# A change to a kernel

A Trainium2 kernel in raw Bass. Each change is traced through the code before it is run; then its result is given, and at the end why.

## The inputs

From the reference program:

~~~python
D_MODEL = 1024
BATCH = 1
SEQ = 1024
DEPTH = 1
CHUNK = 64
N_MEM = 256
RMS_EPS = 1e-6
NEG_INF = -1e30
D_FF = 2816
ML_HEADS = 4
ML_DV = D_MODEL // 8
ML_DQK = ML_DV // 2
ML_V_W = ML_HEADS * ML_DV
ML_QK_W = ML_HEADS * ML_DQK
CONV_W = 4
SW_QHEADS = 8
SW_KVHEADS = 2
SW_DH = 64
SW_Q_W = SW_QHEADS * SW_DH
SW_KV_W = SW_KVHEADS * SW_DH
WINDOW = 128
WIN_CHUNKS = WINDOW // CHUNK
ROPE_THETA = 500000.0
ROT_DIM = SW_DH // 4
MX_HEADS = 4
MX_DH = 128
MX_W = MX_HEADS * MX_DH
N_BRANCH = 3
IN_SIZES = (ML_QK_W, ML_QK_W, ML_V_W, ML_HEADS, ML_HEADS, ML_V_W,
            SW_Q_W, SW_KV_W, SW_KV_W, MX_W, N_BRANCH * D_MODEL)
IN_TOTAL = int(sum(IN_SIZES))
IN_SPLITS = [int(s) for s in np.cumsum(IN_SIZES)[:-1]]
kernel_name = "hybrid_mlstm_swa_memattn_macaron"
~~~

The reference program's inputs, by name, type and shape:

~~~text
x: float32 [1, 1024, 1024]
mem: float32 [1, 256, 1024]
positions: int32 [1, 1024]
ffn1_norm: float32 [1, 1024]
ffn1_w_in: float32 [1, 1024, 5632]
ffn1_w_out: float32 [1, 2816, 1024]
mix_norm: float32 [1, 1024]
mem_norm: float32 [1, 1024]
w_in: float32 [1, 1024, 5896]
b_gate: float32 [1, 3072]
ml_conv_q: float32 [1, 4, 256]
ml_conv_k: float32 [1, 4, 256]
ml_b_i: float32 [1, 4]
ml_b_f: float32 [1, 4]
ml_out_norm: float32 [1, 512]
sw_q_norm: float32 [1, 64]
sw_k_norm: float32 [1, 64]
sw_sinks: float32 [1, 8]
mx_w_kv: float32 [1, 1024, 1024]
mx_q_norm: float32 [1, 128]
mx_k_norm: float32 [1, 128]
w_br_ml: float32 [1, 512, 1024]
w_br_sw: float32 [1, 512, 1024]
w_br_mx: float32 [1, 512, 1024]
w_out: float32 [1, 1024, 1024]
ffn2_norm: float32 [1, 1024]
ffn2_w_in: float32 [1, 1024, 5632]
ffn2_w_out: float32 [1, 2816, 1024]
~~~

## The kernel

This version passes the check below. Parts that the changes do not touch are left out, as marked.

~~~python
import math
from contextlib import ExitStack
import numpy as np
import concourse.bass as bass
from concourse import mybir
F32 = mybir.dt.float32
F32R = mybir.dt.float32r
I32 = mybir.dt.int32
ALU = mybir.AluOpType
ACT = mybir.ActivationFunctionType
AX = mybir.AxisListType
P = 128
D = 1024
KD = D // P
T = 1024
HT = T // 2
# ... lines 17 to 19 left out
NMEM = 256
NG = 24
NT = T // P
MLH = 4
SWH = 8
MXH = 4
EPS = 1e-6
NEG = -1e30
WIN = 192
B_FFN1 = 0
# ... lines 30 to 39 stand in the diff
for _n, _w in (("ffn1", KD), ("mix", KD), ("ffn2", KD), ("mem", KD), ("bgate", NG), ("convq", 8),
               ("convk", 8), ("mlnorm", 4), ("swq", 1), ("swk", 1), ("mxq", 1), ("mxk", 1),
               ("sink", SWH), ("bi", 1), ("bf", 1), ("inv", 1), ("eps", 1)):
    COLS[_n] = (sum(w for _, w in COLS.values()), _w)
NCOL = sum(w for _, w in COLS.values())
C_ID, C_ONE, C_BLK, C_PERM, C_MASK = (P * i for i in range(5))
# ... lines 46 to 52 left out
def build(nc, xT, memT, pos, wts, cols_d, const_d, sel_d, out):
    with ExitStack() as top:
        sem_names = []
        def sem(name):
            sem_names.append(name)
            return top.enter_context(nc.semaphore(name))
        def era(side):
            st = ExitStack()
            def sb(name, shape, dt=F32):
                return st.enter_context(nc.sbuf_tensor(name, shape, dt, side=side))
# ... lines 63 to 65 left out
        base, sb = era("left")
# ... lines 67 to 70 left out
        cols = sb("cols", [P, NCOL])
# ... lines 72 to 75 left out
        ident = cst[:, C_ID:C_ID + P]
        ones = cst[:, C_ONE:C_ONE + P]
        blk64 = cst[:, C_BLK:C_BLK + P]
        perm = cst[:, C_PERM:C_PERM + P]
        mask = cst[:, C_MASK:C_MASK + P]
        blk2 = cst[:, C_BLK2:C_BLK2 + 2]
        eh, sb = era("left")
        h_hi = sb("h_hi", [P, KD, T], F32R)
        h_lo = sb("h_lo", [P, KD, T], F32R)
        em_, sb = era("left")
# ... lines 86 to 92 left out
        e1, sb = era("right")
        x1 = sb("x1", [P, KD, T])
# ... lines 95 to 97 left out
        ey, sb = era("right")
        y_c = sb("y_c", [P, 4, T])
        y_b = sb("y_b", [P, 4, T])
        m1, sb = era("right")
        kv_all = sb("kv_all", [P, 2, 64 + T])
        rope_c = sb("rope_c", [P, T])
        rope_s = sb("rope_s", [P, T])
        ck = sb("ck", [P, MXH, NMEM])
        cv = sb("cv", [P, 2, 4 * P])
        rq = sb("rq", [P, NT, 12])
        p_mx = sb("p_mx", [P, MXH, NMEM])
        pt_mx = sb("pt_mx", [P, 2 * MXH, P])
        p_sw = sb("p_sw", [P, SWH, P])
        pt_sw = sb("pt_sw", [P, SWH, P])
        q_mx = sb("q_mx", [P, 4, P])
        q_sw = sb("q_sw", [P, 4, P])
        q_rot = sb("q_rot", [P, 4, P])
        q_tmp = sb("q_tmp", [P, 4, P])
        kv_st = sb("kv_st", [P, 2, WIN])
        v_win = sb("v_win", [P, 2, P])
        gst1 = [sb(f"gst1_{i}", [P, HT]) for i in range(2)]
        gains = sb("gains", [P, 2])
        rq_st = sb("rq_st", [P, 12])
        m_mx, nb_mx, sum_mx, ri_mx = (sb(n, [P, MXH]) for n in ("m_mx", "nb_mx", "sum_mx", "ri_mx"))
        m_sw, nb_sw, sum_sw, ri_sw, es_in, es = (sb(n, [P, SWH]) for n in ("m_sw", "nb_sw", "sum_sw", "ri_sw", "es_in", "es"))
        negrow = sb("negrow", [1, 2 * P])
# ... lines 124 to 126 left out
        m2, sb = era("right")
        y_a = sb("y_a", [P, 4, T])
        m2b, sb = era("right")
        ml_q = sb("ml_q", [P, 2, T])
# ... lines 131 to 140 stand in the diff
        m2e, sb = era("right")
        sel = sb("sel", [4, 6 * P])
        ks = sb("ks", [P, MLH, P])
# ... lines 144 to 158 stand in the diff
        ex, sb = era("left")
        x2 = sb("x2", [P, KD, T])
        eyh, sb = era("left")
# ... lines 162 to 165 left out
        eg, sb = era("right")
# ... lines 167 to 173 left out
        e2, sb = era("left")
# ... lines 175 to 179 left out
        bank = [top.enter_context(nc.psum_tensor(f"bank{i}", [P, HT], F32)) for i in range(4)]
        wide = [top.enter_context(nc.psum_tensor(f"wide{i}", [P, 2 * HT], F32)) for i in range(2)]
        bank += [wide[i // 2][:, (i % 2) * HT:(i % 2 + 1) * HT] for i in range(4)]
        bank = [b if i >= 4 else b[:, :] for i, b in enumerate(bank)]
        raw_loaded = [sem(f"raw_loaded{i}") for i in range(2)]
        w_hi_ready = sem("w_hi_ready")
# ... lines 186 to 192 stand in the diff
        mem_sq, mem_acc, mem_sum, mem_rms, mem_rstd, mem_h, mem_hi, mem_ready = (
            sem(n) for n in ("mem_sq", "mem_acc", "mem_sum", "mem_rms", "mem_rstd", "mem_h", "mem_hi", "mem_ready"))
# ... lines 195 to 214 left out
        def done(j):
            return j + 2
        def prev(j):
            return j + 1
# ... lines 219 to 226 left out
        gate_full, gate_done = sem("gate_full"), sem("gate_done")
# ... lines 228 to 230 left out
            "q_mx_ready", "q_sw_ready", "kv_ready", "rq_tile", "s1_done", "mx_max", "mx_bias", "rope_t", "rope_x",
# ... lines 232 to 234 left out
        sw_small = sem("sw_small")
        ml_small, row_init = sem("ml_small"), sem("row_init")
        y_split, yh_ready, m_full, m_prod, gated = (sem(n) for n in ("y_split", "yh_ready", "m_full", "m_prod", "gated"))
# ... lines 238 to 257 stand in the diff
            act.wait_ge(gate_done, g * 2 + (t + 3))
            act.dma_start(gate_scr[bass.ds(g, 1), :, half(t)].rearrange("a p n -> p (a n)"), gst[t][:, :]
                          ).then_inc(gate_stored[t], 16)
        sqs = [p_sw[:, :, :].rearrange("p a b -> p (a b)"), pt_sw[:, :, :].rearrange("p a b -> p (a b)")]
        p_mxf = p_mx[:, :, :].rearrange("p a b -> p (a b)")
        pt_mxf = pt_mx[:, :, :].rearrange("p a b -> p (a b)")
        ckf = ck[:, :, :].rearrange("p a b -> p (a b)")
        w0, w1 = wide[0][:, :], wide[1][:, :]
        k_raw = kv_all[:, 0, 64:64 + T]
        def tile_of(ap, j):
            return ap[:, :, bass.ds(j * P, P)]
        def mix1_pe(pe, feature_group, first_blocks):
# ... lines 270 to 323 left out
            pe.wait_ge(ck_ready, 1)
# ... lines 325 to 385 stand in the diff
            act.dma_start(pos_i, pos).then_inc(pos_in, 16)
# ... lines 387 to 413 left out
            for s in (mx_exp, sw_exp, v_win_ready, mx_pt, sw_pt, y_c_done, y_b_done):
                act.sem_inc(s, 1)
# ... lines 416 to 455 stand in the diff
                ins.then_inc(own, 1)
# ... lines 457 to 519 left out
            dve.scalar_tensor_tensor(ckf, ckf, gains[:, 1:2], sqs[0], ALU.mult, ALU.mult).then_inc(ck_ready, 1)
            dve.wait_ge(rq_ready, 1)
            for s in (q_mx_ready, q_sw_ready, kv_ready, rq_tile, mx_max, mx_bias, rope_t, rope_x, q_rot_ready, mx_rinv,
# ... lines 523 to 574 stand in the diff
        (ml_staged, v_staged, b_rows, b_kqv, qd_ready, e_arg, e_exp, e_masked, sc_ready, em_copied, kv_tok, wv_done,
         numden, c_upd, num_copied, den_abs, num_sq, c_new, dn_ready, d2_ready, ms_done, t_ready, t_ok, t_root,
         t_inv, y_norm, y_a_done) = [lsem(n) for n in (
# ... lines 578 to 581 left out
        sqn = wvx[:, 2:4, :].rearrange("p a b -> p (a b)")
        zrow, irow, lrow, mrow = cpad[0][0:4, 0:T], cpad[1][0:4, 0:T], cacc[0:4, :], reset[:, :]
# ... lines 584 to 590 stand in the diff
                pe.wait_ge(split_ready, n + 1)
                for t in range(2):
# ... lines 593 to 595 left out
                    else:
# ... lines 597 to 611 stand in the diff
                        pe.matmul(bank[2][:, h * P:(h + 1) * P], sel[:, h * P:(h + 1) * P], rws[:, 0, :], start=True, stop=True)
                    pe.wait_ge(em_copied, prev(j))
                    for h in range(MLH):
# ... lines 615 to 623 stand in the diff
                        pe.matmul(bank[5][:, h * P:(h + 1) * P], ks[:, h, :], ml_q[:, h // 2, bass.ds(j * P, P)], start=True, stop=True)
                    pe.wait_ge(t_ready, prev(j))
# ... lines 626 to 628 left out
                    pe.wait_ge(den_abs, prev(j))
# ... lines 630 to 636 stand in the diff
                    pe.matmul(bank[7], ones, ml_e[:, :, :].rearrange("p a b -> p (a b)"), start=True, stop=False, skip_group_check=True)
                    for h in range(MLH):
# ... lines 639 to 645 left out
                    pe.wait_ge(wv_done, done(j))
                    for h in range(MLH):
                        r = 64 * (h % 2)
# ... lines 649 to 660 stand in the diff
                act.activation((ml_q if f < 2 else ml_k)[:, f % 2, :], cacc[:, :], ACT.Silu).then_inc(ml_silu, 1)
# ... lines 662 to 667 left out
            act.activation(lrow, lrow, ACT.Ln, bias=ones[0:4, 0:1]).then_inc(row_ln, 1)
            act.wait_ge(row_step, 3)
            act.activation(rows[64:68, :], mrow, ACT.Exp, scale=-1.0).then_inc(row_exp, 1)
# ... lines 671 to 677 stand in the diff
                    if t == 0:
                        act.wait_ge(p_full, 10 + f + 1)
                    else:
                        act.wait_ge(block_done, B_MIX2 + f + 1)
# ... lines 682 to 697 stand in the diff
                    act.activation(ef, ef, ACT.Exp).then_inc(e_exp, 1)
                    act.wait_ge(b_kqv, done(j))
                    for o in range(2):
# ... lines 701 to 721 stand in the diff
            for k, (where, value) in enumerate(inits):
# ... lines 723 to 775 left out
            for i in range(4):
                dve.wait_ge(o_free, 2 * i + 2)
                dve.tensor_scalar(y_a[:, i, :], y_a[:, i, :], col("mlnorm", i), None, ALU.mult).then_inc(y_a_gain, 1)
# ... lines 779 to 808 stand in the diff
                                      ).then_inc(e_masked, 1)
                    dve.wait_ge(e_masked, done(j))
# ... lines 811 to 818 stand in the diff
                        ins = dve.scalar_tensor_tensor(c_st[r:r + 64, h, :], c_st[r:r + 64, h, :], dec[r:r + 64, pr:pr + 1],
                                                       bank[5][r:r + 64, pr * 2 * P:(pr + 1) * 2 * P], ALU.mult, ALU.add)
                    ins.then_inc(c_new, 1)
                    dve.wait_ge(den_abs, done(j))
# ... lines 823 to 837 stand in the diff
            return B_MERGE + b if p == 0 else B_MERGE + 3 + 5 * (p - 1) + (b if b < 2 else 4)
# ... lines 839 to 928 left out
        def _(sp):
# ... lines 930 to 933 left out
            def load_gate(g, m, uses):
                if uses:
                    sp.wait_ge(gated, uses)
                elif g == "c0":
                    sp.wait_ge(y_split, 12)
# ... lines 939 to 946 stand in the diff
            sp.dma_start(memx[:, :, :], memT).then_inc(mem_in, 16)
            with sp.Fori(1, B_MIX1 // 2 + 1) as i:
# ... lines 949 to 1093 left out
        def _(act):
            def norm(i, x, f, hi):
                order = NORM_ORDER[i]
                def squares(first, end):
# ... lines 1098 to 1104 stand in the diff
                            dst = f["rs"][:, t, :]
# ... lines 1106 to 1111 left out
                def root(t):
                    act.wait_ge(sum_ready, 2 * i + t + 1)
                    act.activation(norm_s[:, t, :], norm_bank[t][:, 0:4], ACT.Sqrt, bias=col("eps"), scale=1.0 / D).then_inc(rms_ready, 1)
# ... lines 1115 to 1179 left out
        def _(dve):
            def norm(i, x, f, hi, lo, gain, outs=None):
# ... lines 1182 to 1201 left out
                def scale(t, k):
# ... lines 1203 to 1209 left out
                def split_h(t, k):
                    n = 16 * i + 8 * t + k
                    dve.wait_ge(h_hi_ready, n + 1)
                    dve.tensor_tensor(lo[:, k, half(t)], f["hf"][:, k % 2, :], hi[:, k, half(t)], ALU.subtract).then_inc(h_ready, 1)
                if i == 0:
                    for o in range(16):
# ... lines 1216 to 1223 stand in the diff
                        outs(o, o + 1)
# ... lines 1225 to 1323 left out
def weight_stream(w):
# ... lines 1325 to 1330 left out
    def ffn(w_in, w_out):
        blocks = []
# ... lines 1333 to 1343 left out
    gate = [feature(gates, g) for g in range(NG)]
# ... lines 1345 to 1354 stand in the diff
    for p in range(4):
# ... lines 1356 to 1388 left out
    cst, sel = constants()
# ... lines 1390 to 1406 left out
~~~

## The check

Each version is built for the chip and then run in the instruction-level simulator with its race detector on. The run must end, and the outputs must be finite and agree with the reference within bounds. A version can fail by a data race, a semaphore race, a deadlock, NaN or inf, wrong values, a read of memory that it has not written, or a refusal by the build. The simulator fills memory that was never written with NaN and refuses most reads of bytes that still belong to an earlier tile. The race detector takes semaphore waits and drains, with what follows from them, as order. Queue order serves between TensorE's matmuls and transposes, except in the row-tile case below; on another engine it does not order a compute instruction's write after an earlier compute instruction's read, whatever the distance. It also counts as data races, when nothing orders them, two engines on one PSUM bank and 32-partition quadrant, reads included; two matmuls from different row tiles of one tiling mode into one bank and quadrant; and two Pool instructions in which different Q7 cores both read or both write the same 16 partitions, the cores being counted from each operand's start partition. A wait on an engine's compute instruction covers its earlier compute instructions. Most reads of SBUF or PSUM bytes last written under another tensor's name are refused, padding included.

## Change 1, to the kernel above

~~~diff
--- before.py
+++ after.py
@@ -30,10 +30,11 @@
 B_MIX1 = B_FFN1 + 6 * NPAIR
 N_MIX1 = 18
 B_GATE1 = B_MIX1 + N_MIX1
-B_MIX2 = B_GATE1 + 16
+GATES1 = 12
+B_MIX2 = B_GATE1 + GATES1
 N_MIX2 = 13
 B_GATE2 = B_MIX2 + N_MIX2
-B_MERGE = B_GATE2 + 8
+B_MERGE = B_GATE2 + NG - GATES1
 B_FFN2 = B_MERGE + 20
 NB = B_FFN2 + 6 * NPAIR
 COLS = {}
@@ -131,10 +132,11 @@
         ml_k = sb("ml_k", [P, 2, T])
         ml_v = sb("ml_v", [P, 4, T])
         rows = sb("rows", [68, T])
-        cw = sb("cw", [36, T])
+        cwt = sb("cwt", [P, NT, 8])
         m2d, sb = era("right")
         cpad = [sb(f"cpad{i}", [P, 3 + T]) for i in range(2)]
         cacc = sb("cacc", [P, T])
+        cw = sb("cw", [36, T])
         reset = sb("reset", [4, T])
         mst = sb("mst", [4, NT])
         m2d.close()
@@ -144,15 +146,16 @@
         ktok = sb("ktok", [P, MLH, 64])
         vs = sb("vs", [P, 4, P])
         qd = sb("qd", [P, 2, P])
-        rws = sb("rws", [4, 5, P])
-        cwt = sb("cwt", [P, 8])
+        rws = sb("rws", [4, 3, P])
         dec = sb("dec", [P, 2])
+        cw_st = sb("cw_st", [P, 8])
         ml_e = sb("ml_e", [P, 4, P])
         em_sb = sb("em_sb", [P, 4 * P])
+        t_sb = sb("t_sb", [P, 4 * P])
         wvx = sb("wvx", [P, 4, 2 * P])
         num_sb = sb("num_sb", [P, 4 * P])
         c_st = sb("c_st", [P, MLH, 2 * P])
-        gst2 = [sb("gst2", [P, HT])] * 2
+        gst2 = [sb(f"gst2_{i}", [P, HT]) for i in range(2)]
         m2e.close()
         m2b.close()
         eh.close()
@@ -186,7 +189,7 @@
         split_ready = sem("split_ready")
         block_done = sem("block_done")
         const_in, cols_in, mem_in, pos_in, sel_in = (sem(n) for n in ("const_in", "cols_in", "mem_in", "pos_in", "sel_in"))
-        x_in = [sem(f"x_in{i}") for i in range(KD)]
+        x_in = [sem(f"x_in{i}") for i in range(KD // 2)]
         x_saved, x_back, out_done = sem("x_saved"), sem("x_back"), sem("out_done")
         gate_stored = [sem(f"gate_stored{i}") for i in range(2)]
         gt_in = {g: sem(f"gt_in_{g}") for g in gt}
@@ -238,20 +241,22 @@
         waited = sem("waited")
         def apart(eng):
             eng.sem_inc(waited, 1)
+        STEP = 4
+        def gate_at(block0, gate0, i, u, k):
+            b, t = divmod(3 * u + k, 2)
+            return i * 6 + (block0 + b), (block0 + b) % 2, i * 6 + (gate0 + b), t
         def gate_group(pe, feature_group, n, slot, g, t):
             if t == 0:
                 pe.wait_ge(split_ready, n + 1)
             pe.wait_ge(gate_done, g * 2 + (t + 1))
             mm = feature_group(bank[t], slot, h_hi, h_lo, half(t))
             mm.then_inc(block_done if t else gate_full, 1)
-        def gate_tanh(act, n, g, t, gst):
+        def gate_tanh(act, n, _, g, t, gst):
             if t == 0:
                 act.wait_ge(gate_full, g + 1)
             else:
                 act.wait_ge(block_done, n + 1)
             act.wait_ge(gate_stored[t], g * 16 + 16)
-            if gst[0] is gst[1]:
-                act.wait_ge(gate_stored[1 - t], g * 16 + 16 * (1 + t))
             apart(act)
             act.activation(gst[t][:, :], bank[t], ACT.Tanh, bias=cols[:, bass.ds(g + COLS["bgate"][0], 1)],
                            scale=0.5).then_inc(gate_done, 1)
@@ -325,61 +330,61 @@
             pe.wait_ge(cv_ready, 1)
             for s in (s1_done, s2_done, mx_turned, sw_turned, mx_out, sw_out):
                 pe.sem_inc(s, 1)
-            with pe.Fori(0, NT) as j:
-                n = j * 2 + B_GATE1
-                pe.wait_ge(q_mx_ready, done(j))
-                pe.wait_ge(mx_pt, prev(j))
-                for h in range(MXH):
-                    pe.matmul(w0[:, h * NMEM:(h + 1) * NMEM], q_mx[:, h, :], ck[:, h, :], start=True, stop=True)
-                pe.wait_ge(q_sw_ready, done(j))
-                pe.wait_ge(y_b_done, prev(j))
-                pe.matmul(bank[3], perm, q_sw[:, :, :].rearrange("p a b -> p (a b)"), start=True, stop=True)
-                pe.wait_ge(kv_ready, done(j))
-                pe.wait_ge(y_c_done, prev(j))
-                for w in range(2):
-                    mm = pe.transpose(bank[2][:, w * P:(w + 1) * P], kv_st[:, 1, 64 * w:64 * w + P], ident)
-                mm.then_inc(s1_done, 1)
-                gate_group(pe, feature_group, n, 0, j * 2, 0)
-                pe.wait_ge(q_rot_ready, done(j))
-                pe.wait_ge(sw_pt, prev(j))
-                pe.wait_ge(neg_done, prev(j))
-                for g in range(2):
-                    pe.matmul(w1[:, g * HT:(g + 1) * HT], negrow[0:1, 0:P],
-                              negrow[0:1, P:2 * P].unsqueeze(1).broadcast_to([1, 4, P]), start=True, stop=False,
-                              skip_group_check=True)
-                    for i in range(4):
+            with pe.Fori(0, NT // STEP) as i:
+                for u in range(STEP):
+                    j = i * STEP + u
+                    pe.wait_ge(q_mx_ready, done(j))
+                    pe.wait_ge(mx_pt, prev(j))
+                    for h in range(MXH):
+                        pe.matmul(w0[:, h * NMEM:(h + 1) * NMEM], q_mx[:, h, :], ck[:, h, :], start=True, stop=True)
+                    pe.wait_ge(q_sw_ready, done(j))
+                    pe.wait_ge(y_b_done, prev(j))
+                    pe.matmul(bank[3], perm, q_sw[:, :, :].rearrange("p a b -> p (a b)"), start=True, stop=True)
+                    pe.wait_ge(kv_ready, done(j))
+                    pe.wait_ge(y_c_done, prev(j))
+                    for w in range(2):
+                        mm = pe.transpose(bank[2][:, w * P:(w + 1) * P], kv_st[:, 1, 64 * w:64 * w + P], ident)
+                    mm.then_inc(s1_done, 1)
+                    gate_group(pe, feature_group, *gate_at(B_GATE1, 0, i, u, 0))
+                    pe.wait_ge(q_rot_ready, done(j))
+                    pe.wait_ge(sw_pt, prev(j))
+                    pe.wait_ge(neg_done, prev(j))
+                    for g in range(2):
+                        pe.matmul(w1[:, g * HT:(g + 1) * HT], negrow[0:1, 0:P],
+                                  negrow[0:1, P:2 * P].unsqueeze(1).broadcast_to([1, 4, P]), start=True, stop=False,
+                                  skip_group_check=True)
+                        for c in range(4):
+                            for w in range(2):
+                                mm = pe.matmul(w1[64 * w:64 * w + 64, g * HT + c * P:g * HT + (c + 1) * P],
+                                               q_rot[64 * g:64 * g + 64, c, 64 * w:64 * w + 64],
+                                               kv_st[64 * g:64 * g + 64, 0, 64 * w:64 * w + P], start=False, stop=(c == 3 and w == 1),
+                                               skip_group_check=True)
+                    mm.then_inc(s2_done, 1)
+                    gate_group(pe, feature_group, *gate_at(B_GATE1, 0, i, u, 1))
+                    pe.wait_ge(mx_p_ready, done(j))
+                    for h in range(MXH):
+                        for kk in range(2):
+                            mm = pe.transpose(w0[:, (2 * h + kk) * P:(2 * h + kk + 1) * P], p_mx[:, h, kk * P:(kk + 1) * P], ident)
+                    mm.then_inc(mx_turned, 1)
+                    pe.wait_ge(sw_p_ready, done(j))
+                    for h in range(SWH):
+                        mm = pe.transpose(w1[:, h * P:(h + 1) * P], p_sw[:, h, :], ident)
+                    mm.then_inc(sw_turned, 1)
+                    pe.wait_ge(mx_pt, done(j))
+                    pe.wait_ge(v_win_ready, done(j))
+                    for h in range(MXH):
+                        for kk in range(2):
+                            mm = pe.matmul(bank[2][:, h * P:(h + 1) * P], cv[:, kk, h * P:(h + 1) * P], pt_mx[:, 2 * h + kk, :],
+                                           start=kk == 0, stop=kk == 1)
+                    mm.then_inc(mx_out, 1)
+                    gate_group(pe, feature_group, *gate_at(B_GATE1, 0, i, u, 2))
+                    pe.wait_ge(sw_pt, done(j))
+                    b3 = bank[3].rearrange("p (i c) -> p i c", i=4)
+                    for g in range(2):
                         for w in range(2):
-                            mm = pe.matmul(w1[64 * w:64 * w + 64, g * HT + i * P:g * HT + (i + 1) * P],
-                                           q_rot[64 * g:64 * g + 64, i, 64 * w:64 * w + 64],
-                                           kv_st[64 * g:64 * g + 64, 0, 64 * w:64 * w + P], start=False, stop=(i == 3 and w == 1),
-                                           skip_group_check=True)
-                mm.then_inc(s2_done, 1)
-                gate_group(pe, feature_group, n, 0, j * 2, 1)
-                pe.wait_ge(mx_p_ready, done(j))
-                for h in range(MXH):
-                    for kk in range(2):
-                        mm = pe.transpose(w0[:, (2 * h + kk) * P:(2 * h + kk + 1) * P], p_mx[:, h, kk * P:(kk + 1) * P], ident)
-                mm.then_inc(mx_turned, 1)
-                gate_group(pe, feature_group, n + 1, 1, j * 2 + 1, 0)
-                pe.wait_ge(sw_p_ready, done(j))
-                for h in range(SWH):
-                    mm = pe.transpose(w1[:, h * P:(h + 1) * P], p_sw[:, h, :], ident)
-                mm.then_inc(sw_turned, 1)
-                pe.wait_ge(mx_pt, done(j))
-                pe.wait_ge(v_win_ready, done(j))
-                for h in range(MXH):
-                    for kk in range(2):
-                        mm = pe.matmul(bank[2][:, h * P:(h + 1) * P], cv[:, kk, h * P:(h + 1) * P], pt_mx[:, 2 * h + kk, :],
-                                       start=kk == 0, stop=kk == 1)
-                mm.then_inc(mx_out, 1)
-                gate_group(pe, feature_group, n + 1, 1, j * 2 + 1, 1)
-                pe.wait_ge(sw_pt, done(j))
-                b3 = bank[3].rearrange("p (i c) -> p i c", i=4)
-                for g in range(2):
-                    for w in range(2):
-                        mm = pe.matmul(b3[64 * g:64 * g + 64, :, 64 * w:64 * w + 64], v_win[:, w, 64 * g:64 * g + 64],
-                                       pt_sw[:, 4 * g:4 * g + 4, 64 * w:64 * w + 64], start=True, stop=True)
-                mm.then_inc(sw_out, 1)
+                            mm = pe.matmul(b3[64 * g:64 * g + 64, :, 64 * w:64 * w + 64], v_win[:, w, 64 * g:64 * g + 64],
+                                           pt_sw[:, 4 * g:4 * g + 4, 64 * w:64 * w + 64], start=True, stop=True)
+                    mm.then_inc(sw_out, 1)
         def mix1_act(act):
             act.wait_ge(x_saved, 16)
             act.wait_ge(h_ready, 32)
@@ -416,40 +421,40 @@
             act.sem_inc(gate_done, 2)
             for t in range(2):
                 act.sem_inc(gate_stored[t], 16)
-            with act.Fori(0, NT) as j:
-                n = j * 2 + B_GATE1
-                act.wait_ge(mx_bias, done(j))
-                act.wait_ge(mx_turned, prev(j))
-                for h in range(MXH):
-                    ins = act.activation(p_mx[:, h, :], w0[:, h * NMEM:(h + 1) * NMEM], ACT.Exp, bias=nb_mx[:, h:h + 1],
-                                         scale=rq_st[:, h:h + 1], accum_out=sum_mx[:, h:h + 1])
-                ins.then_inc(mx_exp, 1)
-                act.wait_ge(sw_out, prev(j))
-                act.activation(v_win[:, :, :].rearrange("p a b -> p (a b)"), bank[2][:, 0:2 * P], ACT.Copy).then_inc(v_win_ready, 1)
-                gate_tanh(act, n, j * 2, 0, gst1)
-                act.wait_ge(sw_bias, done(j))
-                act.wait_ge(sw_turned, prev(j))
-                act.activation(es[:, :], es_in[:, :], ACT.Exp)
-                for h in range(SWH):
-                    c = 4 + 2 * (h % 4) + h // 4
-                    ins = act.activation(p_sw[:, h, :], w1[:, h * P:(h + 1) * P], ACT.Exp, bias=nb_sw[:, h:h + 1],
-                                         scale=rq_st[:, c:c + 1], accum_out=sum_sw[:, h:h + 1])
-                ins.then_inc(sw_exp, 1)
-                gate_tanh(act, n, j * 2, 1, gst1)
-                act.wait_ge(mx_turned, done(j))
-                act.wait_ge(mx_out, prev(j))
-                act.activation(pt_mxf, w0, ACT.Copy).then_inc(mx_pt, 1)
-                gate_tanh(act, n + 1, j * 2 + 1, 0, gst1)
-                act.wait_ge(sw_turned, done(j))
-                act.wait_ge(sw_out, prev(j))
-                act.activation(sqs[1], w1, ACT.Copy).then_inc(sw_pt, 1)
-                act.wait_ge(mx_out, done(j))
-                apart(act)
-                act.activation(tile_of(y_c, j), bank[2].rearrange("p (a b) -> p a b", a=4), ACT.Copy).then_inc(y_c_done, 1)
-                gate_tanh(act, n + 1, j * 2 + 1, 1, gst1)
-                act.wait_ge(sw_out, done(j))
-                apart(act)
-                act.activation(tile_of(y_b, j), bank[3].rearrange("p (a b) -> p a b", a=4), ACT.Copy).then_inc(y_b_done, 1)
+            with act.Fori(0, NT // STEP) as i:
+                for u in range(STEP):
+                    j = i * STEP + u
+                    act.wait_ge(mx_bias, done(j))
+                    act.wait_ge(mx_turned, prev(j))
+                    for h in range(MXH):
+                        ins = act.activation(p_mx[:, h, :], w0[:, h * NMEM:(h + 1) * NMEM], ACT.Exp, bias=nb_mx[:, h:h + 1],
+                                             scale=rq_st[:, h:h + 1], accum_out=sum_mx[:, h:h + 1])
+                    ins.then_inc(mx_exp, 1)
+                    act.wait_ge(sw_out, prev(j))
+                    act.activation(v_win[:, :, :].rearrange("p a b -> p (a b)"), bank[2][:, 0:2 * P], ACT.Copy).then_inc(v_win_ready, 1)
+                    gate_tanh(act, *gate_at(B_GATE1, 0, i, u, 0), gst1)
+                    act.wait_ge(sw_bias, done(j))
+                    act.wait_ge(sw_turned, prev(j))
+                    act.activation(es[:, :], es_in[:, :], ACT.Exp)
+                    for h in range(SWH):
+                        c = 4 + 2 * (h % 4) + h // 4
+                        ins = act.activation(p_sw[:, h, :], w1[:, h * P:(h + 1) * P], ACT.Exp, bias=nb_sw[:, h:h + 1],
+                                             scale=rq_st[:, c:c + 1], accum_out=sum_sw[:, h:h + 1])
+                    ins.then_inc(sw_exp, 1)
+                    gate_tanh(act, *gate_at(B_GATE1, 0, i, u, 1), gst1)
+                    act.wait_ge(mx_turned, done(j))
+                    act.wait_ge(mx_out, prev(j))
+                    act.activation(pt_mxf, w0, ACT.Copy).then_inc(mx_pt, 1)
+                    act.wait_ge(sw_turned, done(j))
+                    act.wait_ge(sw_out, prev(j))
+                    act.activation(sqs[1], w1, ACT.Copy).then_inc(sw_pt, 1)
+                    act.wait_ge(mx_out, done(j))
+                    apart(act)
+                    act.activation(tile_of(y_c, j), bank[2].rearrange("p (a b) -> p a b", a=4), ACT.Copy).then_inc(y_c_done, 1)
+                    gate_tanh(act, *gate_at(B_GATE1, 0, i, u, 2), gst1)
+                    act.wait_ge(sw_out, done(j))
+                    apart(act)
+                    act.activation(tile_of(y_b, j), bank[3].rearrange("p (a b) -> p a b", a=4), ACT.Copy).then_inc(y_b_done, 1)
         def mix1_dve(dve):
             step = [0]
             def chain(ins):
@@ -523,52 +528,55 @@
                       mx_p_ready, sw_max, sw_bias, sw_rinv, sw_p_ready, neg_done):
                 dve.sem_inc(s, 1)
             rqt = rq_st[:, 4:12].rearrange("p (i g) -> p g i", g=2)
-            with dve.Fori(0, NT) as j:
-                dve.wait_ge(s1_done, prev(j))
-                dve.tensor_copy(q_mx[:, :, :], tile_of(y_c, j)).then_inc(q_mx_ready, 1)
-                dve.wait_ge(q_rot_ready, prev(j))
-                dve.tensor_scalar(q_sw[:, :, :], tile_of(y_b, j), gains[:, 0:1], None, ALU.mult).then_inc(q_sw_ready, 1)
-                dve.wait_ge(s2_done, prev(j))
-                dve.tensor_copy(kv_st[:, :, :], kv_all[:, :, bass.ds(j * P, WIN)]).then_inc(kv_ready, 1)
-                dve.wait_ge(sw_exp, prev(j))
-                dve.tensor_copy(rq_st[:, :], rq[:, bass.ds(j, 1), :].rearrange("p a b -> p (a b)")).then_inc(rq_tile, 1)
-                dve.wait_ge(s1_done, done(j))
-                dve.tensor_reduce(m_mx[:, :], w0.rearrange("p (h k) -> p h k", h=MXH), AX.X, ALU.max).then_inc(mx_max, 1)
-                dve.wait_ge(mx_max, done(j))
-                dve.wait_ge(rq_tile, done(j))
-                dve.scalar_tensor_tensor(nb_mx[:, :], m_mx[:, :], -1.0, rq_st[:, 0:4], ALU.mult, ALU.mult).then_inc(mx_bias, 1)
-                dve.tensor_tensor(q_tmp[:, :, :], bank[3].rearrange("p (a b) -> p a b", a=4),
-                                  rope_s[:, bass.ds(j * P, P)].unsqueeze(1).broadcast_to([P, 4, P]), ALU.mult).then_inc(rope_t, 1)
-                dve.wait_ge(q_sw_ready, done(j))
-                dve.tensor_tensor(q_rot[:, :, :], q_sw[:, :, :],
-                                  rope_c[:, bass.ds(j * P, P)].unsqueeze(1).broadcast_to([P, 4, P]), ALU.mult).then_inc(rope_x, 1)
-                dve.wait_ge(rope_t, done(j))
-                dve.wait_ge(rope_x, done(j))
-                dve.tensor_tensor(q_rot[:, :, :], q_rot[:, :, :], q_tmp[:, :, :], ALU.add).then_inc(q_rot_ready, 1)
-                dve.wait_ge(mx_exp, done(j))
-                dve.reciprocal(ri_mx[:, :], sum_mx[:, :]).then_inc(mx_rinv, 1)
-                dve.wait_ge(mx_rinv, done(j))
-                dve.tensor_tensor(p_mx[:, :, :], p_mx[:, :, :], ri_mx[:, :].unsqueeze(2).broadcast_to([P, MXH, NMEM]),
-                                  ALU.mult).then_inc(mx_p_ready, 1)
-                dve.wait_ge(s2_done, done(j))
-                dve.memset(negrow[0:1, P:P + 64], 0.0).then_inc(neg_done, 1)
-                dve.tensor_reduce(m_sw[:, :], w1.rearrange("p (h k) -> p h k", h=SWH), AX.X, ALU.max).then_inc(sw_max, 1)
-                dve.wait_ge(sw_max, done(j))
-                dve.tensor_tensor(m_sw[:, :].rearrange("p (g i) -> p g i", g=2), m_sw[:, :].rearrange("p (g i) -> p g i", g=2),
-                                  rqt, ALU.mult).then_inc(sw_small, 1)
-                dve.wait_ge(sw_small, j * 4 + 1)
-                sink = cols[:, COLS["sink"][0]:COLS["sink"][0] + SWH]
-                dve.tensor_tensor(m_sw[:, :], m_sw[:, :], sink, ALU.max).then_inc(sw_small, 1)
-                dve.wait_ge(sw_small, j * 4 + 2)
-                dve.tensor_scalar(nb_sw[:, :], m_sw[:, :], -1.0, None, ALU.mult).then_inc(sw_small, 1)
-                dve.tensor_tensor(es_in[:, :], sink, m_sw[:, :], ALU.subtract).then_inc(sw_bias, 1)
-                dve.wait_ge(sw_exp, done(j))
-                dve.tensor_tensor(sum_sw[:, :], sum_sw[:, :], es[:, :], ALU.add).then_inc(sw_small, 1)
-                dve.wait_ge(sw_small, j * 4 + 4)
-                dve.reciprocal(ri_sw[:, :], sum_sw[:, :]).then_inc(sw_rinv, 1)
-                dve.wait_ge(sw_rinv, done(j))
-                dve.tensor_tensor(p_sw[:, :, :], p_sw[:, :, :], ri_sw[:, :].unsqueeze(2).broadcast_to([P, SWH, P]),
-                                  ALU.mult).then_inc(sw_p_ready, 1)
+            with dve.Fori(0, NT // STEP) as i:
+                for u in range(STEP):
+                    j = i * STEP + u
+                    dve.wait_ge(s1_done, prev(j))
+                    dve.tensor_copy(q_mx[:, :, :], tile_of(y_c, j)).then_inc(q_mx_ready, 1)
+                    dve.wait_ge(q_rot_ready, prev(j))
+                    dve.tensor_scalar(q_sw[:, :, :], tile_of(y_b, j), gains[:, 0:1], None, ALU.mult).then_inc(q_sw_ready, 1)
+                    dve.wait_ge(s2_done, prev(j))
+                    dve.tensor_copy(kv_st[:, :, :], kv_all[:, :, bass.ds(j * P, WIN)]).then_inc(kv_ready, 1)
+                    dve.wait_ge(sw_exp, prev(j))
+                    dve.tensor_copy(rq_st[:, :], rq[:, bass.ds(j, 1), :].rearrange("p a b -> p (a b)")).then_inc(rq_tile, 1)
+                    dve.wait_ge(s1_done, done(j))
+                    dve.tensor_reduce(m_mx[:, :], w0.rearrange("p (h k) -> p h k", h=MXH), AX.X, ALU.max).then_inc(mx_max, 1)
+                    dve.wait_ge(mx_max, done(j))
+                    dve.wait_ge(rq_tile, done(j))
+                    dve.scalar_tensor_tensor(nb_mx[:, :], m_mx[:, :], -1.0, rq_st[:, 0:4], ALU.mult, ALU.mult).then_inc(mx_bias, 1)
+                    dve.tensor_tensor(q_tmp[:, :, :], bank[3].rearrange("p (a b) -> p a b", a=4),
+                                      rope_s[:, bass.ds(j * P, P)].unsqueeze(1).broadcast_to([P, 4, P]), ALU.mult).then_inc(rope_t, 1)
+                    dve.wait_ge(q_sw_ready, done(j))
+                    dve.tensor_tensor(q_rot[:, :, :], q_sw[:, :, :],
+                                      rope_c[:, bass.ds(j * P, P)].unsqueeze(1).broadcast_to([P, 4, P]), ALU.mult).then_inc(rope_x, 1)
+                    dve.wait_ge(rope_t, done(j))
+                    dve.wait_ge(rope_x, done(j))
+                    dve.tensor_tensor(q_rot[:, :, :], q_rot[:, :, :], q_tmp[:, :, :], ALU.add).then_inc(q_rot_ready, 1)
+                    dve.wait_ge(mx_exp, done(j))
+                    dve.reciprocal(ri_mx[:, :], sum_mx[:, :]).then_inc(mx_rinv, 1)
+                    dve.wait_ge(mx_rinv, done(j))
+                    dve.tensor_tensor(p_mx[:, :, :], p_mx[:, :, :], ri_mx[:, :].unsqueeze(2).broadcast_to([P, MXH, NMEM]),
+                                      ALU.mult).then_inc(mx_p_ready, 1)
+                    dve.wait_ge(s2_done, done(j))
+                    dve.memset(negrow[0:1, P:P + 64], 0.0).then_inc(neg_done, 1)
+                    dve.tensor_reduce(m_sw[:, :], w1.rearrange("p (h k) -> p h k", h=SWH), AX.X, ALU.max).then_inc(sw_max, 1)
+                    dve.wait_ge(sw_max, done(j))
+                    dve.tensor_tensor(m_sw[:, :].rearrange("p (g i) -> p g i", g=2), m_sw[:, :].rearrange("p (g i) -> p g i", g=2),
+                                      rqt, ALU.mult).then_inc(sw_small, 1)
+                    dve.wait_ge(sw_small, j * 4 + 1)
+                    sink = cols[:, COLS["sink"][0]:COLS["sink"][0] + SWH]
+                    dve.tensor_tensor(m_sw[:, :], m_sw[:, :], sink, ALU.max).then_inc(sw_small, 1)
+                    dve.wait_ge(sw_small, j * 4 + 2)
+                    dve.tensor_scalar(nb_sw[:, :], m_sw[:, :], -1.0, None, ALU.mult).then_inc(sw_small, 1)
+                    dve.tensor_tensor(es_in[:, :], sink, m_sw[:, :], ALU.subtract).then_inc(sw_bias, 1)
+                    dve.wait_ge(sw_exp, done(j))
+                    dve.tensor_tensor(sum_sw[:, :], sum_sw[:, :], es[:, :], ALU.add).then_inc(sw_small, 1)
+                    dve.wait_ge(sw_small, j * 4 + 4)
+                    dve.reciprocal(ri_sw[:, :], sum_sw[:, :]).then_inc(sw_rinv, 1)
+                    dve.wait_ge(sw_rinv, done(j))
+                    dve.tensor_tensor(p_sw[:, :, :], p_sw[:, :, :], ri_sw[:, :].unsqueeze(2).broadcast_to([P, SWH, P]),
+                                      ALU.mult).then_inc(sw_p_ready, 1)
+        cw_turned, cwt_ready = sem("cw_turned"), sem("cwt_ready")
         o_free, conv_step, ml_silu, q_scaled, zi_ready, zabs, row_ln, row_step, row_arg, row_exp, y_a_gain = (sem(n) for n in (
             "o_free", "conv_step", "ml_silu", "q_scaled", "zi_ready", "zabs", "row_ln", "row_step", "row_arg", "row_exp",
             "y_a_gain"))
@@ -584,7 +592,7 @@
         def by_chunk(ap):
             return ap.rearrange("p (c t) -> p c t", t=P)
         def mix2_pe(pe, feature_group):
-            pe.wait_ge(gate_done, 2 + 32)
+            pe.wait_ge(gate_done, 2 + 2 * GATES1)
             pe.wait_ge(y_b_done, done(NT - 1))
             for f in range(N_MIX2):
                 n = B_MIX2 + f
@@ -597,15 +605,18 @@
                         pe.wait_ge(p_free, 28 + q - 3 if q >= 4 else 28)
                     mm = feature_group(bank[q % 4], n % 2, h_hi, h_lo, half(t))
                     mm.then_inc(block_done if t else p_full, 1)
+                if f == 8:
+                    pe.wait_ge(row_exp, 3)
+                    for c in range(NT):
+                        mm = pe.transpose(bank[4][:, 36 * c:36 * (c + 1)], cw[:, c * P:(c + 1) * P], ident[0:36, 0:36])
+                    mm.then_inc(cw_turned, 1)
             pe.wait_ge(o_free, 8)
             pe.wait_ge(sel_in, 16)
             for s in (b_rows, b_kqv, numden, c_upd, ms_done):
                 pe.sem_inc(s, 1)
-            with pe.Fori(0, NT // 2) as i:
-                for u in range(2):
-                    j = i * 2 + u
-                    n = j + B_GATE2
-                    slot = (B_GATE2 + u) % 2
+            with pe.Fori(0, NT // STEP) as i:
+                for u in range(STEP):
+                    j = i * STEP + u
                     pe.wait_ge(ml_staged, done(j))
                     pe.wait_ge(num_copied, prev(j))
                     for h in range(MLH):
@@ -615,9 +626,7 @@
                         pe.matmul(bank[3][:, h * P:(h + 1) * P], sel[:, h * P:(h + 1) * P], rws[:, 2, :], start=True, stop=True)
                     pe.wait_ge(qd_ready, prev(j))
                     for pr in range(2):
-                        pe.matmul(bank[4][:, pr * P:(pr + 1) * P], sel[:, (4 + pr) * P:(5 + pr) * P], rws[:, 1, :], start=True, stop=True)
-                    for k in range(2):
-                        mm = pe.transpose(bank[4][:, 2 * P + 4 * k:2 * P + 4 * k + 4], rws[:, 3 + k, :], ident[0:4, 0:4])
+                        mm = pe.matmul(bank[4][:, pr * P:(pr + 1) * P], sel[:, (4 + pr) * P:(5 + pr) * P], rws[:, 1, :], start=True, stop=True)
                     mm.then_inc(b_rows, 1)
                     pe.wait_ge(c_new, prev(j))
                     for h in range(MLH):
@@ -630,7 +639,7 @@
                     for h in range(MLH):
                         mm = pe.transpose(bank[7][:, h * P:(h + 1) * P], vs[:, h, :], ident)
                     mm.then_inc(b_kqv, 1)
-                    gate_group(pe, feature_group, n, slot, j + 16, 0)
+                    gate_group(pe, feature_group, *gate_at(B_GATE2, GATES1, i, u, 0))
                     pe.wait_ge(sc_ready, done(j))
                     pe.wait_ge(kv_tok, done(j))
                     pe.wait_ge(qd_ready, done(j))
@@ -649,12 +658,13 @@
                         mm = pe.matmul(bank[5][r:r + 64, (h // 2) * 2 * P:(h // 2 + 1) * 2 * P], ktok[:, h, :],
                                        wvx[:, h, :], start=True, stop=True)
                     mm.then_inc(c_upd, 1)
+                    gate_group(pe, feature_group, *gate_at(B_GATE2, GATES1, i, u, 1))
                     pe.wait_ge(num_sq, done(j))
                     pe.matmul(bank[6], ones, sqn, start=True, stop=True).then_inc(ms_done, 1)
-                    gate_group(pe, feature_group, n, slot, j + 16, 1)
+                    gate_group(pe, feature_group, *gate_at(B_GATE2, GATES1, i, u, 2))
         def mix2_act(act):
             for t in range(2):
-                act.wait_ge(gate_stored[t], 16 * 17)
+                act.wait_ge(gate_stored[t], 16 * (GATES1 + 1))
             act.wait_ge(y_b_done, done(NT - 1))
             for f in range(4):
                 act.wait_ge(conv_step, 4 * (f + 1))
@@ -671,7 +681,7 @@
             act.wait_ge(row_arg, 2)
             act.activation(rows[32:36, :], zrow, ACT.Exp).then_inc(row_exp, 1)
             act.activation(cw[32:36, :], irow, ACT.Exp).then_inc(row_exp, 1)
-            act.wait_ge(row_exp, 3)
+            act.wait_ge(cw_turned, 1)
             act.dma_start(sel[:, :], sel_d).then_inc(sel_in, 16)
             for f in range(9, 13):
                 for t in range(2):
@@ -682,16 +692,18 @@
                     act.activation(y_a[:, f - 9, half(t)], bank[(2 * f + t) % 4], ACT.Sigmoid).then_inc(o_free, 1)
             for s in (v_staged, e_exp, em_copied, kv_tok, num_copied, den_abs, num_sq, d2_ready, t_root):
                 act.sem_inc(s, 1)
-            with act.Fori(0, NT // 2) as i:
-                for u in range(2):
-                    j = i * 2 + u
-                    n = j + B_GATE2
+            def root(j):
+                act.wait_ge(t_ok, done(j))
+                act.activation(t_sb[:, :], t_sb[:, :], ACT.Sqrt).then_inc(t_root, 1)
+            with act.Fori(0, NT // STEP) as i:
+                for u in range(STEP):
+                    j = i * STEP + u
                     act.wait_ge(numden, prev(j))
                     act.wait_ge(wv_done, prev(j))
                     apart(act)
                     act.activation(vs[:, :, :], tile_of(ml_v, j), ACT.Copy).then_inc(v_staged, 1)
                     act.wait_ge(b_rows, done(j))
-                    act.wait_ge(y_norm, prev(j))
+                    act.wait_ge(t_ready, prev(j))
                     act.activation(em_sb[:, :], bank[3], ACT.Copy).then_inc(em_copied, 1)
                     act.wait_ge(e_arg, done(j))
                     ef = ml_e[:, :, :].rearrange("p a b -> p (a b)")
@@ -701,21 +713,25 @@
                         act.activation(ktok[:, o:MLH:2, :], bank[6].rearrange("p (a b) -> p a b", a=4)[:, o:MLH:2, 64 * o:64 * o + 64],
                                        ACT.Copy)
                     act.activation(vs[:, :, :].rearrange("p a b -> p (a b)"), bank[7], ACT.Copy).then_inc(kv_tok, 1)
-                    gate_tanh(act, n, j + 16, 0, gst2)
+                    gate_tanh(act, *gate_at(B_GATE2, GATES1, i, u, 0), gst2)
+                    if u:
+                        root(j - 1)
+                        act.wait_ge(y_norm, prev(j))
                     act.wait_ge(numden, done(j))
                     act.activation(num_sb[:, :], bank[2], ACT.Copy).then_inc(num_copied, 1)
                     act.wait_ge(c_upd, done(j))
                     act.wait_ge(num_copied, done(j))
                     act.activation(sqn, num_sb[:, :], ACT.Square).then_inc(num_sq, 1)
                     act.activation(dabs, bank[7], ACT.Abs).then_inc(den_abs, 1)
+                    gate_tanh(act, *gate_at(B_GATE2, GATES1, i, u, 1), gst2)
                     act.wait_ge(dn_ready, done(j))
                     act.activation(em_sb[:, :], em_sb[:, :], ACT.Square, scale=EPS ** 0.5).then_inc(d2_ready, 1)
-                    act.wait_ge(t_ok, done(j))
-                    act.activation(em_sb[:, :], em_sb[:, :], ACT.Sqrt).then_inc(t_root, 1)
-                    gate_tanh(act, n, j + 16, 1, gst2)
+                    if u == STEP - 1:
+                        root(j)
+                    gate_tanh(act, *gate_at(B_GATE2, GATES1, i, u, 2), gst2)
         def mix2_dve(dve):
             for t in range(2):
-                dve.wait_ge(gate_stored[t], 16 * 17)
+                dve.wait_ge(gate_stored[t], 16 * (GATES1 + 1))
             dve.wait_ge(y_b_done, done(NT - 1))
             inits = [(cpad[0][:, 0:3], 0.0), (cpad[1][:, 0:3], 0.0), (rows[:, :], 0.0), (cw[:, :], 0.0),
                      (reset[:, :], 1.0), (mst[:, :], 0.0)]
@@ -779,30 +795,42 @@
             dve.wait_ge(y_a_gain, 4)
             dve.wait_ge(row_exp, 3)
             dve.wait_ge(q_scaled, 1)
+            dve.wait_ge(cw_turned, 1)
+            turned = bank[4][:, 0:36 * NT].rearrange("p (c r) -> p c r", r=36)
+            for k in range(2):
+                dve.tensor_copy(cwt[:, :, 4 * k:4 * k + 4], turned[:, :, 32 * k:32 * k + 4]).then_inc(cwt_ready, 1)
+            dve.wait_ge(cwt_ready, 2)
             dve.memset(c_st[:, :, :], 0.0).then_inc(row_init, 1)
             dve.memset(ks[:, :, :], 0.0).then_inc(row_init, 1)
             dve.wait_ge(row_init, len(inits) + 3)
             for s in (ml_staged, qd_ready, e_arg, e_masked, sc_ready, wv_done, c_new, dn_ready, t_ready, t_ok, t_inv,
                       y_norm, y_a_done):
                 dve.sem_inc(s, 1)
-            with dve.Fori(0, NT // 2) as i:
-                for u in range(2):
-                    j = i * 2 + u
+            def finish(j):
+                dve.wait_ge(t_root, done(j))
+                dve.reciprocal(t_sb[:, :], t_sb[:, :]).then_inc(t_inv, 1)
+                dve.wait_ge(t_inv, done(j))
+                dve.tensor_tensor(num_sb[:, :], num_sb[:, :], t_sb[:, :], ALU.mult).then_inc(y_norm, 1)
+                dve.wait_ge(y_norm, done(j))
+                dve.tensor_tensor(tile_of(y_a, j), tile_of(y_a, j), by_chunk(num_sb[:, :]), ALU.mult).then_inc(y_a_done, 1)
+            with dve.Fori(0, NT // STEP) as i:
+                for u in range(STEP):
+                    j = i * STEP + u
                     tok = bass.ds(j * P, P)
                     dve.wait_ge(c_upd, prev(j))
-                    for k, row in enumerate((rows[0:4, tok], rows[32:36, tok], rows[64:68, tok], cw[0:4, tok], cw[32:36, tok])):
-                        dve.tensor_copy(rws[:, k, :], row)
+                    for k in range(3):
+                        dve.tensor_copy(rws[:, k, :], rows[32 * k:32 * k + 4, tok])
                     for o in range(2):
                         r = 64 * o
                         ins = dve.tensor_copy(ks[r:r + 64, o:MLH:2, :], ml_k[r:r + 64, :, tok])
                     ins.then_inc(ml_staged, 1)
+                    dve.tensor_copy(cw_st[:, :], cwt[:, bass.ds(j, 1), :].rearrange("p a b -> p (a b)")).then_inc(ml_small, 1)
                     dve.wait_ge(b_rows, done(j))
-                    dve.tensor_copy(cwt[:, :], bank[4][:, 2 * P:2 * P + 8]).then_inc(ml_small, 1)
                     dve.tensor_copy(dec[:, :].unsqueeze(2), by_chunk(bank[4][:, 0:2 * P])[:, :, P - 1:P]).then_inc(ml_small, 1)
                     dve.tensor_tensor(qd[:, :, :], tile_of(ml_q, j), by_chunk(bank[4][:, 0:2 * P]), ALU.mult).then_inc(qd_ready, 1)
                     dve.wait_ge(ml_small, j * 2 + 2)
                     for h in range(MLH):
-                        ins = dve.tensor_scalar(ml_e[:, h, :], bank[2][:, h * P:(h + 1) * P], cwt[:, h:h + 1], 0.0, ALU.add, ALU.min)
+                        ins = dve.tensor_scalar(ml_e[:, h, :], bank[2][:, h * P:(h + 1) * P], cw_st[:, h:h + 1], 0.0, ALU.add, ALU.min)
                     ins.then_inc(e_arg, 1)
                     dve.wait_ge(e_exp, done(j))
                     dve.tensor_tensor(ml_e[:, :, :], ml_e[:, :, :], mask.unsqueeze(1).broadcast_to([P, MLH, P]), ALU.mult
@@ -811,8 +839,10 @@
                     dve.wait_ge(b_kqv, done(j))
                     dve.tensor_tensor(ml_e[:, :, :], ml_e[:, :, :], by_chunk(bank[5]), ALU.mult).then_inc(sc_ready, 1)
                     dve.wait_ge(kv_tok, done(j))
-                    dve.tensor_tensor(wvx[:, :, 0:P], vs[:, :, :], cwt[:, 4:8].unsqueeze(2).broadcast_to([P, MLH, P]), ALU.mult)
-                    dve.tensor_copy(wvx[:, :, P:2 * P], cwt[:, 4:8].unsqueeze(2).broadcast_to([P, MLH, P])).then_inc(wv_done, 1)
+                    dve.tensor_tensor(wvx[:, :, 0:P], vs[:, :, :], cw_st[:, 4:8].unsqueeze(2).broadcast_to([P, MLH, P]), ALU.mult)
+                    dve.tensor_copy(wvx[:, :, P:2 * P], cw_st[:, 4:8].unsqueeze(2).broadcast_to([P, MLH, P])).then_inc(wv_done, 1)
+                    if u:
+                        finish(j - 1)
                     dve.wait_ge(c_upd, done(j))
                     for h in range(MLH):
                         r, pr = 64 * (h % 2), h // 2
@@ -823,15 +853,11 @@
                     dve.tensor_tensor(em_sb[:, :], em_sb[:, :], dabs, ALU.max).then_inc(dn_ready, 1)
                     dve.wait_ge(ms_done, done(j))
                     dve.wait_ge(d2_ready, done(j))
-                    dve.scalar_tensor_tensor(em_sb[:, :], bank[6], 1.0 / P, em_sb[:, :], ALU.mult, ALU.add).then_inc(t_ready, 1)
+                    dve.scalar_tensor_tensor(t_sb[:, :], bank[6], 1.0 / P, em_sb[:, :], ALU.mult, ALU.add).then_inc(t_ready, 1)
                     dve.wait_ge(t_ready, done(j))
-                    dve.tensor_scalar(em_sb[:, :], em_sb[:, :], 2.0 ** -116, 2.0 ** 117, ALU.max, ALU.min).then_inc(t_ok, 1)
-                    dve.wait_ge(t_root, done(j))
-                    dve.reciprocal(em_sb[:, :], em_sb[:, :]).then_inc(t_inv, 1)
-                    dve.wait_ge(t_inv, done(j))
-                    dve.tensor_tensor(num_sb[:, :], num_sb[:, :], em_sb[:, :], ALU.mult).then_inc(y_norm, 1)
-                    dve.wait_ge(y_norm, done(j))
-                    dve.tensor_tensor(tile_of(y_a, j), tile_of(y_a, j), by_chunk(num_sb[:, :]), ALU.mult).then_inc(y_a_done, 1)
+                    dve.tensor_scalar(t_sb[:, :], t_sb[:, :], 2.0 ** -116, 2.0 ** 117, ALU.max, ALU.min).then_inc(t_ok, 1)
+                    if u == STEP - 1:
+                        finish(j)
         ys = {"c": y_c, "b": y_b, "a": y_a}
         MERGE = ((("c", 0), ("b", 0)), (("a", 0), ("a", 1)), (("c", 1), ("b", 1)))
         def merge_block(p, b):
@@ -939,8 +965,8 @@
                     for i in range(2):
                         sp.wait_ge(gate_stored[i], 16 * (NG + 1))
                 sp.dma_start(gt[g][:, :], gate_scr[{"a": 0, "b": 8, "c": 16}[g[0]] + m]).then_inc(gt_in[g], 16)
-            for k in range(KD):
-                sp.dma_start(x1[:, k, :], xT[:, k, :]).then_inc(x_in[k], 16)
+            for i, part in enumerate(x_in):
+                sp.dma_start(x1[:, 2 * i:2 * i + 2, :], xT[:, 2 * i:2 * i + 2, :]).then_inc(part, 16)
             sp.dma_start(cst[:, :], const_d).then_inc(const_in, 16)
             for i in range(2):
                 sp.dma_start(raw[i][:, :], wts[i]).then_inc(raw_loaded[i], 16)
@@ -1098,7 +1124,7 @@
                     for o in range(first, end):
                         k, t = order[o]
                         if i == 0 and t == 0:
-                            act.wait_ge(x_in[k], 16)
+                            act.wait_ge(x_in[k // 2], 16)
                         if i:
                             act.wait_ge(x_added, 16 * (PAIRS["ffn1"] + NPAIR if i == 1 else PAIRS["ffn2"]) + 1 + o)
                         if k == 0:
@@ -1216,8 +1242,8 @@
                         add_square(o)
                     for t in range(2):
                         diagonal(t)
-                    for k in range(KD):
-                        dve.wait_ge(x_in[k], 16)
+                    for part in x_in:
+                        dve.wait_ge(part, 16)
                     dve.sem_inc(x_added, 16)
                 else:
                     for o in range(8):
@@ -1345,10 +1371,10 @@
     blocks = ffn(w["ffn1_w_in"], w["ffn1_w_out"])
     blocks += [feature(cq, i) for i in range(4)] + [feature(sq, i) for i in range(4)] + [feature(sk), feature(sv)]
     blocks += [feature(w["mx_w_kv"], i) for i in range(8)]
-    blocks += gate[:16]
+    blocks += gate[:GATES1]
     blocks += [feature(mq, i) for i in range(2)] + [feature(mk, i) for i in range(2)] + [feature(pre)]
     blocks += [feature(mv, i) for i in range(4)] + [feature(mo, i) for i in range(4)]
-    blocks += gate[16:]
+    blocks += gate[GATES1:]
     branch = {"a": w["w_br_ml"], "b": br_sw, "c": w["w_br_mx"]}
     def half_block(b, m):
         return branch[b][:, m * P:(m + 1) * P].reshape(4, P, P).transpose(1, 0, 2).reshape(P, 512)
~~~

### Trace

**Step 1. Hunks.**
- Constants: `GATES1 = 12`; `B_MIX2` and `B_MERGE` follow; blocks reordered to match.
- Memory: `cw` moves to era `m2d`; `cwt` becomes `[P, NT, 8]` in `m2b`; `rws` shrinks; `cw_st`, `t_sb` and a second `gst2` buffer are new.
- `x_in`: four semaphores, two k-slices each.
- `gate_at`, `STEP = 4`; `gate_tanh` loses the shared-buffer wait.
- mix1 PE/ACT/DVE: loops unrolled by 4, three gate halves per tile.
- mix2 PE: transposes of `cw` into bank[4] at f == 8, with `cw_turned`; three gate halves per tile.
- mix2 ACT: `root(j)` deferred one tile for u < 3; `em_copied` waits `t_ready`; `y_norm` waited under `if u`.
- mix2 DVE: `cwt` filled once; `finish(j)` deferred; `t_sb` replaces `em_sb` after `t_ready`.

**Step 2. Gate numbering.** Eight tiles of three halves give 24 halves, so 12 gates per phase. At i=0, u=0, `divmod(3*u+k, 2)` yields (0,0), (0,1), (1,0); at u=1, (1,1), (2,0), (2,1); at i=1, u=3, k=2, b=5, t=1, gate 6+5=11. `i*6` is even, so slot `(block0+b) % 2` is the parity of n. `B_MERGE` adds 12+12 where it added 16+8, so it is unchanged. Half m waits for `gate_done` ≥ 2g+t+1, which with the seed of 2 means half m-2. PE at k=2 needs the k=0 half of the same tile, and before it PE waits `mx_pt` done(j), which ACT signals after its k=1 tanh. The numbering holds without a cycle. The final count is 2+24, as `2 + 2 * GATES1` asks, and each `gate_stored` ends the phase at 16*13.

**Step 3. x_in.** `x_in[k // 2]` is waited for each slice, and each DMA posts 16 on its own semaphore. Slices 0..7 are covered by parts 0..3.

**Step 4. Space.** Right side with `m2e` open: -4096 (cw) +256 (cwt) +2048 (t_sb) +2048 (gst2) -1024 (rws), with the small tile and cw_st cancelling: -768 bytes. With `m2d` open it grows by 256 bytes. Neither is a concern by itself.

**Step 5. cw under m2e tensors.** Can `em_sb` or `t_sb`, now over `cw`, be written before the PE reads `cw`? ACT waits `cw_turned` ≥ 1 before the sel DMA, and DVE waits it before copying `turned`. Both precede their loops. The PE's `row_exp` ≥ 3 wait covers ACT's `cw[32:36]` write. The writer of `cw[0:4]` is in left-out lines; it is not guessed at. Rows 4..31 are memset. Output columns are 36*8 = 288 of the 512 in bank[4]; the operand is 36 partitions with `ident[0:36, 0:36]`. PE overwrites bank[4] in the loop only after `qd_ready` prev(0)=1, which DVE seeds after `cwt_ready` ≥ 2.

**Step 6. Deadlock at f == 8?** PE waits `row_exp` 3 before issuing f = 9. ACT's three exps precede its f = 9..12 loop, and f = 8's matmuls are already issued. DVE supplies `row_arg`; ACT demanded it before f = 9 in the earlier order as well, so it cannot depend on `o_free`. No cycle appears in the printed lines.

**Step 7. cw_st and rws.** Tile j copies `cw_st` after `c_upd` prev(j); PE issued that after `wv_done` of j-1, the last reader. `ml_small` still gains two per tile, so `j * 2 + 2` holds. `rws` rows 0..2 are the only ones used.

**Step 8. em_sb and t_sb.** ACT's `em_sb` write waits `t_ready` prev(j), and the DVE instruction with that increment is the last reader of `em_sb` in j-1. `t_sb` of tile j is written after `finish(j-1)`, which waited `y_norm` done(j-1), past the last read of `t_sb`. Both close.

**Step 9. num_sb.** Who orders ACT's next write of it after its last reader? ACT's write and DVE's accesses are:
- ACT: `act.activation(num_sb[:, :], bank[2], ACT.Copy)` (num_copied).
- DVE in `finish`: `dve.tensor_tensor(num_sb..., t_sb..., ALU.mult).then_inc(y_norm, 1)`, then `dve.wait_ge(y_norm, done(j))`, then `dve.tensor_tensor(tile_of(y_a, j), tile_of(y_a, j), by_chunk(num_sb[:, :]), ALU.mult).then_inc(y_a_done, 1)`.

The last reader is the `y_a` product, which follows `y_norm`.

Tile j=1 (u=1): ACT runs `root(0)`, then `act.wait_ge(y_norm, prev(1))`, value 2, which is the seed plus y_norm of tile 0. That is met when the `num_sb` product lands. It says nothing of the `y_a` product issued after it, which itself waits on the same value.

Next ACT waits `numden` done(1). PE's waits before it are `sc_ready`, `kv_tok` and `qd_ready` at done(1). DVE signals `sc_ready` of tile 1 before `wv_done` and before `finish(0)`, so this chain covers DVE only up to a point earlier than the `y_a` product. `kv_tok` is ACT's own. The printed PE waits offer nothing later from DVE; lines 639 to 645 are left out.

So ACT may overwrite `num_sb` with tile 1's numerators while DVE reads tile 0's normalised ones. The Trainium skill's big-picture page says the engines run in parallel and are ordered only by semaphores, so nothing separates the two.

In the removed code, the `y_a` product of tile j-1 stood before `sc_ready` of j in DVE's order, and `numden` carried that order. Deferring `finish` takes it away.

**Step 10. The same at other tiles.** j=2 and 3 repeat it, as do 5..7. At j=4 (u=0), `finish(3)` ran at the end of tile 3, before `sc_ready` of 4, so `numden` done(4) covers it. The fault therefore sits exactly in the `if u` tiles.

**Step 11. Remaining places.** gst2: each t has its own buffer, and `gate_stored[t]` ≥ 16g+16 guards reuse. `sqn`: the next `wvx` write waits `kv_tok`, after the PE's `b_kqv`, later in PE order than `ms_done`. mix1 bodies keep their waits; only gate positions moved.

**Step 12. Weighing.** One fault stands: DVE's read of `num_sb` for `y_a` against ACT's `num_copied` write, unordered in the printed lines for six tiles. A detector that goes by semaphore order should report it whatever the timing. The unseen writer of `cw[0:4]` ranks below. Numbers may even come out right, and no deadlock is foreseen. The forecast is a data race on `num_sb` at tile 1.

Verdict before the run: it fails with a data race (chance of passing: 6 in 100).

### Result

The version failed with a data race.

~~~text
RaceCondition: Single-core race (core 0)
READ(num_sb) without proper synchronization with prior op WRITE(num_sb) which is Activation instruction #414, but this READ is only synchronized with Activation instructions through #413.
Prior Instruction I-6632 : ACT Activation wait:S[numden]>=R[Activation_tmp_6603] out=[dt.float32@num_sb_set:[[512, 128], [1, 512]]] in=[dt.float32@bank2_set:[[512, 128], [1, 512]], 0, 1, 0] func=ActivationFunctionType.Copy  update:S[num_copied]++1
Current Instruction I-8298 : DVE TensorTensor out=[dt.float32@y_a_set:R[DVE_tmp_8299][[4096, 128], [1024, 4], [1, 128]]] in=[dt.float32@y_a_set:R[DVE_tmp_8299][[4096, 128], [1024, 4], [1, 128]], dt.float32@num_sb_set:[[512, 128], [1, 512]]] op=AluOpType.mult  update:S[y_a_done]++1
~~~

## Trying a fix

Step 9 found it. I-6632 is the `num_copied` write of `num_sb`, Activation instruction #414; I-8298 is the `y_a_done` product, whose read is ordered only through #413. The message names no tile. ACT needs the completion of that last reader, hence `y_a_done` instead of `y_norm`.

~~~diff
--- before.py
+++ after.py
@@ -717,5 +717,5 @@
                     if u:
                         root(j - 1)
-                        act.wait_ge(y_norm, prev(j))
+                        act.wait_ge(y_a_done, prev(j))
                     act.wait_ge(numden, done(j))
                     act.activation(num_sb[:, :], bank[2], ACT.Copy).then_inc(num_copied, 1)
~~~

`y_a_done` is seeded with 1 and gains 1 per tile, so `prev(j)` counts the product of tile j-1, and also `y_norm` before it. `finish(j - 1)` needs only `root(j - 1)`, which ACT issues before the wait, so no cycle arises. The next increment follows `t_root` of tile j, after the wait. Tile 4 keeps its order through `sc_ready` and `numden`. Space is unchanged; what remains is a later fault in left-out lines. Chance of passing: 88 in 100.

The patched version passed the check.

The run confirms the cause; the patch was not run on a chip. It is a cure: the copy into `num_sb` follows the completion of the product that last reads it. No legitimate overlap is lost, since only that copy beside that read was the race, and the deferred `finish` stays. Calling `finish(j - 1)` just before the `sc_ready` product would also order the pair through `numden`, provided that its increment, which is in left-out lines, follows the PE's wait for `sc_ready`; it would give up part of the deferral.

## Why change 1 failed

A buffer may be overwritten by another engine only after a wait that counts its last reader's own increment or one ordered after it; an increment from an earlier instruction of that engine does not cover it. The rule comes from the code's semaphores and the skill's architecture page, where unsynchronised access by parallel engines is a hazard. Before the change, ACT's wait for `e_arg` of tile j already carried this order, since DVE issued the `y_a` product of tile j-1 before all of tile j. A chip could likewise multiply `y_a` by the next tile's raw numerators (not run).

The trace in hindsight. Step 9 decided it, and step 10's exemption of j=4 holds, leaving six tiles: 1, 2, 3, 5, 6 and 7. Recounted: 24 gate halves, -768 bytes on the right side, 288 columns of bank[4]. Step 5 left the writer of `cw[0:4]` open, and step 9 left PE lines 639 to 645 open; the message shows that nothing there orders the pair. The patched version, with only the wait changed, met no fault in the simulator at `cw`, the gate numbering or the f == 8 transposes.

To carry over. When the tail of a loop body is deferred into the next trip, find the last reader of each buffer it uses and check that the next writer on another engine waits for that reader's own increment or one ordered after it, not for an earlier step of the same tail.
